# A change to a kernel

A Trainium2 kernel in raw Bass. Each change is traced through the code before it is run; then its result is given, and at the end why.

## The inputs

From the reference program:

~~~python
D_MODEL = 1024
BATCH = 1
SEQ = 512
DEPTH = 1
HEAD_DIM = 64
FOX_HEADS = 8
NSA_HEADS = 8
NSA_KV_HEADS = 2
CMP_BLOCK = 32
CMP_STRIDE = 16
CMP_HIDDEN = 256
SLC_BLOCK = 64
SLC_TOPK = 16
WINDOW = 512
Q_BLOCK = 128
N_GROUPS = 4
EXPERTS_PER_GROUP = 4
N_EXPERTS = N_GROUPS * EXPERTS_PER_GROUP
TOP_K_IN_GROUP = 2
D_EXPERT = 512
RMS_EPS = 1e-6
NEG_INF = -1e30
FORCE_SCORE = 1e4
FOX_W = FOX_HEADS * HEAD_DIM
NSA_W = NSA_HEADS * HEAD_DIM
NSA_KV_W = NSA_KV_HEADS * HEAD_DIM
IN_COLS = (FOX_W, FOX_W, FOX_W, FOX_HEADS,
           NSA_W, NSA_KV_W, NSA_KV_W, NSA_KV_W, NSA_KV_W, NSA_KV_W, NSA_KV_W, 3 * NSA_HEADS,
           D_MODEL, D_MODEL)
D_IN = sum(IN_COLS)
A_HEADS = 8
A_HEAD_DIM = 64
A_WIDTH = A_HEADS * A_HEAD_DIM
DECAY_LORA = 64
ICLR_LORA = 64
DECAY_SCALE = 0.6065306597
GN_EPS = 64e-5
B_HEADS = 8
QK_NOPE_DIM = 64
QK_ROPE_DIM = 32
V_HEAD_DIM = 64
Q_LORA_RANK = 256
KV_LORA_RANK = 128
B_WIDTH = B_HEADS * V_HEAD_DIM
ROPE_THETA = 10000.0
NORM_EPS = 1e-6
def setup_inputs(seed=0):
    out = dict(first_inputs(seed))
    for name, value in second_inputs(seed + 1).items():
        if name != "x":
            out[name + "_2"] = value
    return out
def setup_inputs(seed=0):
    import zlib
    import numpy as np
    out = dict(_drawn_inputs(seed))
    spreads = {}
    factors = {'fox_q_g': 6.794,
     'fox_k_g': 3.632,
     'nsa_q_g': 7.496,
     'nsa_k_g': 5.155,
     'b_router': 8.0,
     'b_gate_2': 23.002,
     'k_k_2': 47.704,
     'gn_bias_2': 57.281,
     'g_q_2': 8.0,
     'g_kv_2': 6.847,
     'w0_2': 3.307,
     'w_decay_up_2': 5.807,
     'w_iclr_up_2': 2.775,
     'k_a_2': 8.0,
     'gn_gain_2': 8.0}
    for name, (base, spread) in spreads.items():
        noise = np.random.default_rng([zlib.crc32(name.encode()), seed]).standard_normal(out[name].shape)
        drawn = base * np.exp(spread * noise) if base else spread * noise
        out[name] = __import__('jax').numpy.asarray(drawn.astype(out[name].dtype))
    for name, factor in factors.items():
        out[name] = (out[name] * factor).astype(out[name].dtype)
    return out
~~~

## The kernel

This version passes the check below. Parts that the changes do not touch are left out, as marked.

~~~python
from contextlib import ExitStack
import numpy as np
import concourse.bass as bass
from concourse import mybir
F32 = mybir.dt.float32
BF16 = mybir.dt.bfloat16
U32 = mybir.dt.uint32
I32 = mybir.dt.int32
ALU = mybir.AluOpType
ACT = mybir.ActivationFunctionType
AX = mybir.AxisListType
EPS = 1e-6
# ... lines 13 to 63 left out
class Eng:
    def __init__(self, eng, own):
        self.eng, self.own, self.n, self.seen = eng, own, 0, {}
# ... lines 67 to 70 left out
    def after(self):
        if self.n:
            self.eng.wait_ge(self.own, self.n)
    def chain(self, f):
        self.after()
        self.n += 1
        return f().then_inc(self.own, 1)
    def count(self, ins):
        self.n += 1
        ins.then_inc(self.own, 1)
class Psum:
# ... lines 82 to 86 left out
    def take(self, pe, ring, key):
        b = self.rings[ring][self.at[ring] % len(self.rings[ring])]
        self.at[ring] += 1
        assert key not in self.table, key
        self.uses[b] += 1
        self.table[key] = (b, self.uses[b])
        if self.uses[b] > 1:
            pe.wait_ge(self.sfree[b], self.uses[b] - 1)
        return self.banks[b]
    def ap(self, key):
        return self.banks[self.table[key][0]]
    def full(self, key):
        return self.sfull[self.table[key][0]]
# ... lines 100 to 107 left out
class Weights:
    def __init__(self, slots, sems):
        self.slots, self.sems, self.count = slots, sems, [0] * len(slots)
        self.table, self.before, self.held, self.ends, self.n = {}, {}, {}, {}, 0
    def plan(self, name, k, cols, loads=1, ring=(0, 1, 2)):
        s = ring[self.n % len(ring)]
        self.n += 1
        self.count[s] += 16 * loads
        self.before[name], self.held[s] = self.held.get(s), name
        v = self.slots[s][:, 0:k * cols].rearrange("p (k n) -> p k n", n=cols)
        self.table[name] = (s, v, self.count[s])
    def ap(self, name):
        return self.table[name][1]
# ... lines 121 to 143 left out
def steps(items, *stages):
    for step in range(len(items) + len(stages) - 1):
        for s, stage in enumerate(stages):
# ... lines 147 to 159 left out
    def take(self, *shape):
        k = int(np.prod(shape))
        assert self.at + k <= self.n, (self.at, k, self.n)
        v = self.t[:, self.at:self.at + k]
        self.at += k
        if len(shape) == 2:
            v = v.rearrange("p (a b) -> p a b", b=shape[1])
        if len(shape) == 3:
            v = v.rearrange("p (a b c) -> p a b c", b=shape[1], c=shape[2])
        return v
# ... lines 170 to 177 left out
def build(nc, a, coff, out, xs_dram, ys_dram):
    with ExitStack() as ctx:
# ... lines 180 to 206 left out
        P = Psum(banks, {"S": (0, 1, 2), "T": (3, 4, 5), "O": (6, 7)},
# ... lines 208 to 287 left out
        mm = pt.matmul
        bar = {"n": 0}
        part = {}
        def barrier(e):
            e.eng.drain().then_inc(s_bar, 1)
            part[e.own.name] = part.get(e.own.name, 0) + 1
            e.wait_ge(s_bar, 4 * part[e.own.name])
# ... lines 295 to 348 left out
        def proj_pe(key, ring, lT, t, nk, w, c0, n):
            s = P.take(pe, ring, key)
            for k in range(nk):
                r = mm(s[:, 0:n], lT[:, k, t * 128:(t + 1) * 128], w[:, k, c0:c0 + n], start=k == 0, stop=k == nk - 1)
# ... lines 353 to 358 left out
        def row_src(name, n):
            src = a[name]
            while len(src.shape) > 1:
                src = src.rearrange("a b -> (a b)") if len(src.shape) == 2 else src.rearrange("a b c -> (a b c)")
            width = src.shape[0] // n
            return width, src.rearrange("(r w) -> r w", w=width)
        def start_sy():
# ... lines 366 to 373 left out
            for i, (name, r, n) in enumerate(rows):
                if i % 2 == 0:
                    width, src = row_src(name, n)
                    nc.sync.dma_start(PR[r:r + n, 0:width], src).then_inc(s_rows[0], 16)
        def start_po():
            po.wait_ge(s_rowz, 1)
            for i, (name, r, n) in enumerate(rows):
                if i % 2 == 1:
                    width, src = row_src(name, n)
                    gt.dma_start(PR[r:r + n, 0:width], src).then_inc(s_rows[1], 16)
# ... lines 384 to 399 left out
        def start_pe():
# ... lines 401 to 403 left out
            s = P.take(pe, "T", "columns")
# ... lines 405 to 409 left out
        class Norm:
# ... lines 411 to 416 left out
            def scale_ac(self, t):
                c = slice(t, t + 1)
                st.activation(self.junk, X[:, t, :], ACT.Square, accum_out=self.ss[:, c]).then_inc(s_square, 1)
                rstd_ac(self.m[:, c], self.y[:, c])
            def scale_ve(self, t, stored=None):
                c = slice(t, t + 1)
# ... lines 423 to 430 left out
            def turn_pe(self, t):
                pe.wait_ge(s_xn, 4 * self.n + t + 1)
                for g in range(2):
                    s = P.take(pe, "T", ("norm", self.tag, t, g))
# ... lines 435 to 449 left out
        class HeadTurn:
# ... lines 451 to 456 left out
            def norm_ac(self, src):
                st.activation(self.sq[self.na % 2], src, ACT.Square).then_inc(s_square, 1)
                self.na += 1
                rstd_ac(self.sm[2], self.sm[3])
            def norm_ve(self, src, free, s, aug, turned):
# ... lines 462 to 471 left out
                r = vt.tensor_tensor(u[:, :, 0:64], src.rearrange("p (h d) -> p h d", d=64), bc(rs, 64), ALU.mult)
# ... lines 473 to 477 left out
            def turn_pe(self, tag, n):
# ... lines 479 to 481 left out
                for g in range(0, self.nh, 4):
                    s = P.take(pe, "T", ("turn", *tag, g))
# ... lines 484 to 495 left out
        for n, x in enumerate(items):
# ... lines 497 to 499 left out
        class Attend:
# ... lines 501 to 505 left out
            def steps_pe(self, tag, qT, kT, V, kd):
                def score(x):
# ... lines 508 to 510 left out
                    mm(s[:, 0:L], qT(h)[0:kd, i * 128:(i + 1) * 128], kT(h)[0:kd, 0:L], start=True, stop=True)
                    mm(s[:, L - 128:L], identb[:, :], causb[:, :], start=False, stop=True,
                       skip_group_check=True).then_inc(P.full(("s", tag, n)), 1)
                def turn(x):
                    i, n = x["i"], x["n"]
                    pe.wait_ge(*P.drained(("s", tag, n)))
                    s = P.take(pe, "T", ("t", tag, n))
                    for j in range(i + 1):
                        r = pt.transpose(s[:, j * 128:(j + 1) * 128], self.p[n % 3][:, j * 128:(j + 1) * 128], ident)
                    r.then_inc(P.full(("t", tag, n)), 1)
                def value(x):
                    i, h, n = x["i"], x["h"], x["n"]
                    o = P.take(pe, "O", ("o", tag, i)) if h == 0 else P.ap(("o", tag, i))
                    pe.wait_ge(*P.drained(("t", tag, n)))
                    for j in range(i + 1):
                        r = mm(o[:, h * 64:(h + 1) * 64], self.pT[n % 3][:, j * 128:(j + 1) * 128], V(h, j),
                               start=j == 0, stop=j == i)
                    if h == 7:
                        r.then_inc(P.full(("o", tag, i)), 1)
                yield from steps(items, score, None, turn, value)
            def steps_ve(self, tag, before, fin):
                def score(x):
                    i, h, n = x["i"], x["h"], x["n"]
                    L = (i + 1) * 128
                    if h == 0 and before is not None:
                        ve.wait_ge(*P.drained(("s", before, 31)))
                    ve.wait_ge(*P.filled(("s", tag, n)))
                    vt.tensor_reduce(self.nm[i][:, h:h + 1], P.ap(("s", tag, n))[:, 0:L], AX.X, ALU.max,
                                     negate=True).then_inc(s_max, 1)
                def turn(x):
                    i, n = x["i"], x["n"]
                    L = (i + 1) * 128
                    ve.wait_ge(*P.filled(("t", tag, n)))
                    vt.tensor_copy(self.pT[n % 3][:, 0:L], P.ap(("t", tag, n))[:, 0:L]).then_inc(
                        P.free(("t", tag, n)), 1)
                def value(x):
                    if x["h"] == 7:
                        ve.wait_ge(*P.filled(("o", tag, x["i"])))
                        fin(x["i"], ("o", tag, x["i"]), self.rs[x["i"]])
                yield from steps(items, score, None, turn, value)
            def steps_ac(self, tag, before):
                def score(x):
                    i, h, n = x["i"], x["h"], x["n"]
                    L = (i + 1) * 128
                    if h == 0 and before is not None:
                        ac.wait_ge(*P.drained(("o", before, i)))
                    ac.wait_ge(*max_h.nxt())
                    st.activation(self.p[n % 3][:, 0:L], P.ap(("s", tag, n))[:, 0:L], ACT.Exp,
                                  bias=self.nm[i][:, h:h + 1],
                                  accum_out=self.rs[i][:, h:h + 1]).then_inc(P.free(("s", tag, n)), 1)
                yield from steps(items, score, None, None, None)
        divided = {}
        def divide_ve(dst, key, rs, ri, gate=None):
            if "key" in divided:
                ve.wait_ge(*P.drained(divided["key"]))
            divided["key"] = key
            ve.chain(lambda: vt.reciprocal(ri, rs))
            if gate is not None:
                ve.chain(lambda: vt.tensor_tensor(ri, ri, gate, ALU.mult))
# ... lines 570 to 577 stand in the diff
        def turn4_ac(key, dst, t, n):
            ac.wait_ge(*P.filled(key))
            st.activation(dst[:, 0:n, t * 128:(t + 1) * 128], P.ap(key)[:, 0:n * 128].rearrange(
                "p (k q) -> p k q", q=128), ACT.Copy).then_inc(P.free(key), 1)
        w1 = a["w_in"][0]
        ar = Place(AR, ARN)
        foxO = ar.take(4, 512)
        nsaO = ar.take(4, 512)
        base1 = ar.at
        qT = ar.take(8, 512)
        kT = ar.take(8, 512)
        fv = ar.take(4, 512)
        gates = small.take(4, 24)
        cum = small.take(4, 8)
        lf = small.take(4, 8)
        tmp8 = small.take(4, 8)
        ncum = small.take(4, 8)
        ones48 = C["ones"][:, 0:8].unsqueeze(2)
        norm1 = Norm("n1", 0, 0, ar.at)
        def fox_v_pe(t):
            norm1.turned(t, pe)
            pe.wait_ge(*W.loaded("fox_v"))
            proj_pe(("fox_v", t), "S", HT, t, 8, W.ap("fox_v"), 0, 512)
            W.last("fox_v", ("fox_v", t))
        def fox_v_ac(t):
            ac.wait_ge(*P.filled(("fox_v", t)))
            st.copy(fv[:, t, :], P.ap(("fox_v", t))).then_inc(P.free(("fox_v", t)), 1)
        def norm1_pe():
            pipe(ALLT, None, norm1.turn_pe, None, lambda t: fox_v_pe(t) if t < 2 else None)
        def norm1_ac():
            def scale(t):
                ac.wait_ge(s_x[t], 16)
                norm1.scale_ac(t)
            pipe(ALLT, scale, None, None, lambda t: fox_v_ac(t) if t < 2 else None)
        def norm1_ve():
            def scale(t):
                ve.wait_ge(s_x[t], 16)
                norm1.scale_ve(t)
            pipe(ALLT, scale, norm1.turn_ve, None, None)
        def forget_pe():
            pe.wait_ge(*W.loaded("gates"))
            for t in ALLT:
                norm1.turned(t, pe)
                proj_pe(("gates", t), "S", HT, t, 8, W.ap("gates"), 0, 32)
            W.last("gates", ("gates", 3))
            fox_v_pe(2)
            pe.wait_ge(s_lf, 1)
            s = P.take(pe, "O", "cum")
            for t in ALLT:
                for j in range(t + 1):
                    r = mm(s[:, t * 8:t * 8 + 8], C["tri"] if j == t else C["ones"], lf[:, j, :],
                           start=j == 0, stop=j == t)
            r.then_inc(P.full("cum"), 1)
        def forget_ve():
            for t in ALLT:
                s = P.ap(("gates", t))
                ve.wait_ge(*P.filled(("gates", t)))
                vt.tensor_tensor(lf[:, t, :], s[:, 0:8], BR[:, 0:8], ALU.add)
                vt.tensor_copy(gates[:, t, :], s[:, 8:32]).then_inc(P.free(("gates", t)), 1)
# ... lines 637 to 722 left out
        def nsa_pe():
# ... lines 724 to 734 left out
            for c in range(2):
                s = P.take(pe, "S", ("nsa_c", c))
                for k in range(8):
                    r = mm(s, wv[:, k, c * 128:(c + 1) * 128], HT[:, k, :], start=k == 0, stop=k == 7)
# ... lines 739 to 778 left out
        def cmp_pe():
            yield 1
            yield 1
            for c, nm_ in enumerate(("k", "v")):
# ... lines 783 to 786 left out
                for j in range(16):
                    r = mm(s[0:62, 0:256], win[c][:, j, :], w1_[:, j, :], start=j == 0, stop=j == 15)
# ... lines 789 to 794 left out
                s = P.take(pe, "T", ("cmp_t", c))
# ... lines 796 to 802 left out
                if c == 0:
                    for hf in range(2):
                        r = mm(s[0:64, 0:64], hidT[:, hf, :], w2_[:, hf, :], start=hf == 0, stop=hf == 1)
# ... lines 806 to 809 left out
                    s = P.take(pe, "T", "kc_t")
                    pt.transpose(s[0:66, 0:64], kcn[0:64, :], ident[0:64, 0:64]).then_inc(P.full("kc_t"), 1)
                else:
                    for g in range(2):
                        for r4 in range(4):
                            for hf in range(2):
                                r = mm(s[32 * r4:32 * r4 + 32, g * 64:g * 64 + 64],
# ... lines 817 to 821 left out
            for i in ALLT:
                pe.wait_ge(*P.drained("kc_t"))
                s = P.take(pe, "S", ("cs", i))
                mm(s[:, 0:256], identb[:, :], mid(cm[:, i, :], 8), start=True, stop=True)
                for h in range(8):
                    r = mm(s[:, h * 32:h * 32 + 32], nq[0:66, h, i * 128:(i + 1) * 128],
                           kcT[0:66, (h // 4) * 32:(h // 4) * 32 + 32], start=False, stop=True, skip_group_check=True)
# ... lines 829 to 831 left out
                s = P.take(pe, "T", ("ct", i))
# ... lines 833 to 839 left out
                for g in range(2):
                    r = mm(s[:, g * 256:(g + 1) * 256], pcT[i % 2][:, g * 128:(g + 1) * 128], vbd[:, g, :],
# ... lines 842 to 844 left out
        def cmp_ac():
            yield 1
            yield 1
            for c, nm_ in enumerate(("k", "v")):
# ... lines 849 to 880 left out
        def cmp_ve():
# ... lines 882 to 890 left out
            for c, nm_ in enumerate(("k", "v")):
# ... lines 892 to 952 left out
        def local_pe():
# ... lines 954 to 958 left out
            for j, tag in enumerate(("slc", "win")):
# ... lines 960 to 976 left out
        mix_n = {x: n for n, x in enumerate(mitems)}
        def merge_pe():
            for t in ALLT:
                turn4_pe(("foT", t), foxO[:, t, :], 4)
                turn4_pe(("noT", t), nsaO[:, t, :], 4)
# ... lines 982 to 984 left out
            def go(x):
# ... lines 986 to 989 left out
                proj_pe(("mu", x), "O", (foT, noT)[b], t, 4, W.ap(("up", c, b)), 0, 512)
                W.last(("gate", c, b), ("mg", x))
                W.last(("up", c, b), ("mu", x))
            def turn(x):
                c, b, t = x
                if b == 1:
                    pe.wait_ge(s_mix, 4 * c + t + 1)
                    turn4_pe(("mt", c, t), mix[:, t, c * 512:(c + 1) * 512], 4)
# ... lines 998 to 1096 left out
        def first_max(dst, src, mx, scr4, sc1):
            ve.chain(lambda: vt.reduce_max(mx, src, AX.X))
            ve.chain(lambda: vt.tensor_tensor(scr4, src, bc(mx, 4), ALU.is_ge))
# ... lines 1100 to 1103 left out
        def route_ve():
# ... lines 1105 to 1160 left out
            for j, (R_, M_) in enumerate(((PO, M1), (PO, M2), (BK, M1), (BK, M2))):
# ... lines 1162 to 1181 left out
        def route_pe():
            pe.wait_ge(s_pick, 1)
            s = P.take(pe, "O", "ranks")
            for t in ALLT:
                for j in range(t + 1):
                    mm(s[:, 16 * t:16 * t + 16], C["stri"] if j == t else C["ones"], MM[:, j, :],
                       start=j == 0, stop=j == t)
            for j in ALLT:
                r = mm(s[:, 64:80], C["ones"], MM[:, j, :], start=j == 0, stop=j == 3)
            r.then_inc(P.full("ranks"), 1)
            s = P.take(pe, "O", "slots")
            for i in range(8):
                pe.wait_ge(s_oneh, i + 1)
                r = mm(s[:, 0:NBLK], ohp[:, i, :], ohb[:, i, :], start=i == 0, stop=i == 7)
# ... lines 1196 to 1204 left out
        def moe_pe():
            def turn(b):
                pe.wait_ge(s_gath[b % 3], 16 * (b // 3 + 1))
                for hf in range(2):
                    s = P.take(pe, "T", ("xt", b, hf))
# ... lines 1210 to 1213 left out
            def gate_up(b):
                for hf in range(2):
                    pe.wait_ge(*P.drained(("xt", b, hf)))
                for n in ("eg", "eu"):
                    pe.wait_ge(*W.loaded((n, b)))
                    s = P.take(pe, "S", (n, b))
                    for k in range(8):
                        r = mm(s, XT[b % 2][:, k, :], W.ap((n, b))[:, k, :], start=k == 0, stop=k == 7)
                    r.then_inc(P.full((n, b)), 1)
                    W.last((n, b), (n, b))
            def down(b):
                pe.wait_ge(*P.drained(("eu", b)))
                s = P.take(pe, "T", ("ht", b))
# ... lines 1227 to 1231 left out
                for c in range(2):
                    s = P.take(pe, "O", ("ey", b, c))
                    for f in range(4):
                        r = mm(s, hT[b % 2][:, f, :], W.ap(("ed", b))[:, f, c * 512:(c + 1) * 512],
# ... lines 1236 to 1293 left out
        def over_sy(ev):
            for b in range(OV):
                if b:
                    sy.eng.wait_ge(s_ovf, ovstep * b)
                for tile, name in ((ov_g, "w_gate"), (ov_u, "w_up"), (ov_d, "w_down")):
                    src = a[name][0][bass.ds(ev[b], 1)].rearrange("a k n -> (a k) n").rearrange(
                        "(k p) n -> p k n", p=128)
                    nc.sync.dma_start(tile, src).then_inc(s_ovd, 16)
# ... lines 1302 to 1310 left out
        def over_pe():
            for b in range(OV):
# ... lines 1313 to 1323 left out
                for i, tile in ((2, ov_g), (3, ov_u)):
                    for k in range(8):
                        r = mm(banks[i], XT0[:, k, :], tile[:, k, :], start=k == 0, stop=k == 7)
# ... lines 1327 to 1332 left out
                for c in range(2):
                    for f in range(4):
                        r = mm(banks[6 + c], hT0[:, f, :], ov_d[:, f, c * 512:(c + 1) * 512], start=f == 0, stop=f == 3)
# ... lines 1336 to 1377 left out
        oA = ar.take(4, 512)
# ... lines 1379 to 1444 left out
        hp = float(np.float32(np.pi / 2))
# ... lines 1446 to 1451 left out
        def rope_ve(dst, src, t, nh, u, sem_out=None):
            cc, s = mid(cosb[:, t, :], nh), mid(sinb[:, t, :], nh)
            vt.tensor_tensor(u[:, 0:nh, 0:16], src[:, :, 16:32], s, ALU.mult)
            vt.tensor_tensor(u[:, 0:nh, 16:32], src[:, :, 0:16], s, ALU.mult)
            vt.tensor_tensor(dst[:, :, 0:16], src[:, :, 0:16], cc, ALU.mult)
            ve.count(vt.tensor_tensor(dst[:, :, 16:32], src[:, :, 16:32], cc, ALU.mult))
# ... lines 1458 to 1527 left out
        def mla_pe():
            for t in ALLT:
                pe.wait_ge(s_lats, t + 1)
                turn4_pe(("cT", t), cb[:, t, :], 3)
            for t in ALLT:
                pe.wait_ge(*P.drained(("cT", t)))
            def project(t):
# ... lines 1535 to 1538 left out
                for hf in range(2):
                    s = P.take(pe, "S", ("ukv", t, hf))
                    mm(s, cT[:, 2, t * 128:(t + 1) * 128], W.ap("ukv")[:, 0, 512 * hf:512 * hf + 512],
# ... lines 1542 to 1544 left out
            def turn(t):
                for i, n in enumerate(("q", "k")):
                    u = qb[(2 * t + i) % 4]
                    pe.wait_ge(s_rope, 2 * t + i + 1)
                    for g in range(2):
                        s = P.take(pe, "T", ("mt", n, t, g))
# ... lines 1551 to 1554 left out
        def mla_ac():
            rstd_ac(mm8, yy8)
            for i, (d_, r_) in enumerate(((sinb, rr), (cosb, rr2))):
# ... lines 1558 to 1613 left out
        feat_at = {n: i for i, n in enumerate(feat_order)}
# ... lines 1615 to 1623 left out
        def feature_pe(name, c0, n):
            pe.wait_ge(*W.loaded(name))
            s = P.take(pe, "S", ("feat", n))
            for k in range(8):
                r = mm(s, W.ap(name)[:, k, c0:c0 + 128], HT[:, k, :], start=k == 0, stop=k == 7)
# ... lines 1629 to 1645 left out
        def features_pe():
# ... lines 1647 to 1651 left out
            for t in ALLT:
                pe.wait_ge(s_ob, t + 1)
                turn4_pe(("obT", t), oB[:, t, :], 4)
# ... lines 1655 to 1658 left out
            for n in range(4):
                for j, p0 in enumerate((0, 64)):
                    s = P.take(pe, "O", ("lora", n, j))
                    mm(s, wl[p0:p0 + 64, n * 128:(n + 1) * 128], wa[p0:p0 + 64, :], start=True,
# ... lines 1663 to 1666 left out
            s = P.take(pe, "O", "key_norms")
            for n in range(4):
                pe.wait_ge(s_ksq, n + 1)
                r = mm(s[0:8, :], hs8[:, n, :], bufs[n % 2], start=n == 0, stop=n == 3)
# ... lines 1671 to 1673 left out
            def chain(n):
# ... lines 1675 to 1678 left out
                s = P.take(pe, "O", ("key_scale", n))
                mm(s, hb8[0:8, n, :], y_, start=True, stop=True).then_inc(P.full(("key_scale", n)), 1)
                pe.wait_ge(s_rk, n + 1)
                s = P.take(pe, "T", ("dia", n))
                for t in ALLT:
                    r = mm(s[:, 2 * t:2 * t + 2], bufs[n % 2][:, t * 128:(t + 1) * 128], sel[:, n, :],
# ... lines 1685 to 1688 left out
        def features_ac():
# ... lines 1690 to 1701 left out
            for n in range(4):
                for j, (col, d_) in enumerate(((37, cumT), (41, aT))):
# ... lines 1704 to 1797 left out
        vTM = aT
# ... lines 1799 to 1801 left out
        beTM, kaTM = xp.take(512), xp.take(512)
# ... lines 1803 to 1808 left out
        Zt = flat(Lp).rearrange("p (h n) -> p h n", n=128)
# ... lines 1810 to 1825 left out
        heads2 = [(n, hp) for n in range(4) for hp in range(2)]
# ... lines 1827 to 1829 left out
        def turn_v_pe():
            for n in range(4):
                s = P.take(pe, "T", ("vt", n))
                for t in ALLT:
                    r = pt.transpose(s[:, t * 128:(t + 1) * 128], vT[:, n, t * 128:(t + 1) * 128], ident)
                r.then_inc(P.full(("vt", n)), 1)
            for n in range(4):
                pe.wait_ge(*P.drained(("vt", n)))
        def turn_v_ac():
            for n in range(4):
                ac.wait_ge(*P.filled(("vt", n)))
                st.copy(vTM[:, :, n * 128:(n + 1) * 128],
                        P.ap(("vt", n)).rearrange("p (t c) -> p t c", c=128)).then_inc(P.free(("vt", n)), 1)
        def chunk_start_po():
            gt.dma_start(gnb[:, 0:512], a["gn_gain_2"].unsqueeze(0).to_broadcast([128, 512])).then_inc(s_gn, 16)
            gt.dma_start(gnb[:, 512:1024], a["gn_bias_2"].unsqueeze(0).to_broadcast([128, 512])).then_inc(s_gn, 16)
            for c in range(2):
                gt.dma_start(bgr[c], bgate[:, 1024 + 512 * c:1536 + 512 * c].to_broadcast([128, 512])).then_inc(
                    s_bg[c], 16)
        def chunk_bias_po(c):
            po.wait_ge(*P.drained(("g2", 1, c, 3)))
            gt.dma_start(bgr[c], bgate[:, 512 * c:512 * c + 512].to_broadcast([128, 512])).then_inc(s_bg[c], 16)
        def inverse_sy():
            for hp in range(2):
                sy.wait_ge(*P.drained(("L", hp)))
            nc.sync.dma_start(Ld.rearrange("(t p) f -> p t f", p=128), Lc).then_inc(s_ld, 16)
            sy.wait_ge(s_ld, 16)
            for h in range(8):
                nc.sync.dma_start(Lp[16 * h:16 * h + 16], blocks_of(Ld, h)).then_inc(s_lp, 16)
        def inverse_po():
            po.wait_ge(s_inv, 31)
            for h in range(8):
                gt.dma_start(blocks_of(Td, h), Tp[16 * h:16 * h + 16]).then_inc(s_td, 16)
            po.wait_ge(s_td, 128)
            gt.dma_start(TTc, Td.rearrange("(t p) f -> p t f", p=128)).then_inc(s_tt, 16)
        def inverse_ve():
            ve.chain(lambda: vt.memset(Tp, 0.0))
            ve.chain(lambda: vt.memset(flat(Tp)[:, 0:1024:33], 1.0))
            ve.wait_ge(s_lp, 128)
            for t0, t1 in rows_of:
                for t in range(t0, t1):
                    tm = tmpT[:, 0:t * t].rearrange("p (j s) -> p j s", s=t)
                    if t > 1:
                        ve.wait_ge(s_inv, t - 1)
                    ve.chain(lambda: vt.tensor_tensor(tm, Tp[:, 0:t, 0:t], mid(Lp[:, t, 0:t], t), ALU.mult))
                    ve.after()
                    vt.reduce_sum(Tp[:, 0:t, t], tm, AX.X).then_inc(s_inv, 1)
                yield 1
        def chunks_pe(ended):
            def ch(x, n, hp, k0, k1):
                return x[64 * hp:64 * hp + 64, n, k0:k1]
            s = [P.take(pe, "T", ("L", hp)) for hp in range(2)]
            for t in ALLT:
                for n in range(4):
                    for i in range(4):
                        for hp in range(2):
                            k0, c0 = 128 * t + 32 * i, 128 * t + 32 * n
                            r = mm(s[hp][32 * i:32 * i + 32, c0:c0 + 32], ch(alT, n, hp, k0, k0 + 32),
                                   ch(beT, n, hp, k0, k0 + 32), start=True, stop=True)
                            if (t, n, i) == (3, 3, 3):
                                r.then_inc(P.full(("L", hp)), 1)
# ... lines 1891 to 1896 stand in the diff
                    s = P.take(pe, "T", (d_, t))
                    for n in range(4):
                        r = pt.transpose(s[:, n * 128:(n + 1) * 128], src[:, n, cs], ident)
                    r.then_inc(P.full((d_, t)), 1)
                yield 1
                s = [P.take(pe, "T", ("akrk", t, hp)) for hp in range(2)]
                for n in range(4):
                    for i in range(4):
                        for j, x in enumerate((alT, rT)):
                            for hp in range(2):
                                k0, c0 = 128 * t + 32 * i, 64 * n + 32 * j
                                r = mm(s[hp][32 * i:32 * i + 32, c0:c0 + 32], ch(kaT, n, hp, k0, k0 + 32),
                                       ch(x, n, hp, k0, k0 + 32), start=True, stop=True)
                                if (n, i, j) == (3, 3, 1):
                                    r.then_inc(P.full(("akrk", t, hp)), 1)
                s = [P.take(pe, "T", ("rb", t, hp)) for hp in range(2)]
                for n in range(4):
                    for hp in range(2):
                        r = mm(s[hp][:, 128 * n:128 * n + 128], ch(beT, n, hp, 128 * t, 128 * t + 128),
                               ch(rT, n, hp, 128 * t, 128 * t + 128), start=True, stop=True)
                        if n == 3:
                            r.then_inc(P.full(("rb", t, hp)), 1)
                yield 1
                pe.wait_ge(s_alp, t + 1)
                s = P.take(pe, "T", ("al", t))
                for n in range(4):
                    r = pt.transpose(s[:, n * 128:(n + 1) * 128], alP[:, n, :], ident)
                r.then_inc(P.full(("al", t)), 1)
                for hp in range(2):
                    pe.wait_ge(*P.drained(("akrk", t, hp)))
                s = P.take(pe, "T", ("akv", t))
                for h in range(8):
                    for i in range(4):
                        q = slice(32 * i, 32 * i + 32)
                        r = mm(s[q, 64 * h:64 * h + 64], AKRK[q, h, 0:32], vTM[q, t, 64 * h:64 * h + 64],
                               start=True, stop=True)
                r.then_inc(P.full(("akv", t)), 1)
                yield 1
                pe.wait_ge(s_tt, 16)
                pe.wait_ge(*P.drained(("al", t)))
                pe.wait_ge(*P.drained(("akv", t)))
                for g in range(2):
                    s = P.take(pe, "T", ("z", t, g))
                    for h in range(4 * g, 4 * g + 4):
                        for i in range(4):
                            q = slice(32 * i, 32 * i + 32)
                            r = mm(s[q, 128 * (h % 4):128 * (h % 4) + 128], TTc[q, t, 32 * h:32 * h + 32],
                                   Bt[q, h, :], start=True, stop=True)
                    r.then_inc(P.full(("z", t, g)), 1)
                yield 1
                for g in range(2):
                    pe.wait_ge(*P.drained(("z", t, g)))
                for hp in range(2):
                    pe.wait_ge(*P.drained(("rb", t, hp)))
                s = P.take(pe, "T", ("q", t))
                for n, hp in heads2:
                    r = mm(s[64 * hp:64 * hp + 64, 128 * n:128 * n + 128], Zt[:, 2 * n + hp, 0:64], RBt[:, 2 * n + hp, :],
# ... lines 1954 to 1967 stand in the diff
                for l, x, w_ in ((RBt, Zt, 0), (AKRK, vTM, 1)):
                    for h in range(8):
                        for i in range(4):
                            q = slice(32 * i, 32 * i + 32)
                            lhs = l[q, h, 32:64] if w_ else l[q, h, q]
# ... lines 1973 to 1978 stand in the diff
                    if b > 0:
                        pe.wait_ge(*P.drained(("r", b - 1)))
                        if i == 0:
                            pe.wait_ge(*P.drained(("q", t)))
                        pe.wait_ge(*P.drained(("m", t, i)))
                        for n in range(4):
                            r = mm(y[q, 128 * n:128 * n + 128], Qt[:, n, 32 * i:32 * i + 32], Rs[(b - 1) % 2][:, n, :],
# ... lines 1986 to 2005 stand in the diff
            for x in Rs:
                gt.memset(x, 0.0).then_inc(s_rz, 1)
            for t in ALLT:
                d4 = drow[:, :, 4 * t:4 * t + 4]
                cs = slice(t * 128, (t + 1) * 128)
                if t in (1, 2):
                    chunk_bias_po(t - 1)
                if t > 0:
                    po.wait_ge(*P.filled(("al", t - 1)))
                gt.tensor_tensor(alP.rearrange("p n (i q) -> p n i q", q=32),
                                 alT[:, :, cs].rearrange("p n (i q) -> p n i q", q=32), bc(d4, 32),
                                 ALU.mult).then_inc(s_alp, 1)
                if t == 0:
                    inverse_po()
                    po.wait_ge(s_tt, 16)
                if t > 0:
                    po.wait_ge(*P.filled(("y", t - 1)))
                    po.wait_ge(*P.filled(("r", 4 * t - 1)))
                gt.tensor_tensor(Qt.rearrange("p n (i q) -> p n i q", q=32),
                                 rT[:, :, cs].rearrange("p n (i q) -> p n i q", q=32), bc(d4, 32),
                                 ALU.mult).then_inc(s_pre, 1)
                for i in range(4):
                    gt.tensor_tensor(Mt[:, i], mid(C["eye64"], 4), bc(drow[:, :, 4 * t + i], 64),
                                     ALU.mult).then_inc(s_pre, 1)
        def chunks_ac(ended):
            for hp in range(2):
                ac.wait_ge(*P.filled(("L", hp)))
                st.copy(Lc.rearrange("p t (n two s) -> p (t n) two s", two=2, s=32)[:, :, hp, :],
                        P.ap(("L", hp)).rearrange("p (t s) -> p t s", s=32)).then_inc(P.free(("L", hp)), 1)
            yield 1
            for _ in rows_of:
                yield 1
            for t in ALLT:
                for nm_, d_ in (("be", beTM), ("ka", kaTM)):
                    ac.wait_ge(*P.filled((nm_, t)))
                    if t > 0:
                        ac.wait_ge(*P.filled(("r", 4 * t - 1)))
                    st.copy(d_, P.ap((nm_, t))).then_inc(P.free((nm_, t)), 1)
                yield 1
                yield 1
                if t > 0:
                    ac.wait_ge(*P.filled(("z", t - 1, 1)))
                ac.wait_ge(*P.filled(("al", t)))
                st.copy(Bt[:, :, 0:64], v8(P.ap(("al", t)))).then_inc(P.free(("al", t)), 1)
                ac.wait_ge(*P.filled(("akv", t)))
                st.copy(Bt[:, :, 64:128], v8(P.ap(("akv", t)))).then_inc(P.free(("akv", t)), 1)
                yield 1
                ac.wait_ge(s_tt, 16)
                if t > 0:
                    ac.wait_ge(*P.filled(("r", 4 * t - 1)))
                for g in range(2):
                    ac.wait_ge(*P.filled(("z", t, g)))
                    st.copy(Zt[:, 4 * g:4 * g + 4, :],
                            P.ap(("z", t, g)).rearrange("p (h n) -> p h n", n=128)).then_inc(P.free(("z", t, g)), 1)
                yield 1
                yield 1
                yield 1
                for i in range(4):
                    b = 4 * t + i
# ... lines 2065 to 2073 left out
                    for hp in range(2):
                        k = slice(64 * hp, 64 * hp + 64)
# ... lines 2076 to 2083 left out
        def chunks_ve(ended):
            yield 1
            yield from inverse_ve()
            for t in ALLT:
# ... lines 2088 to 2116 left out
                y = v8(YB)
                ve.wait_ge(*P.drained(("y", t)))
                ve.chain(lambda: vt.reduce_sum(mu8, y, AX.X))
                ve.chain(lambda: vt.tensor_scalar(mu8, mu8, 1.0 / 64, None, ALU.mult))
                ve.after()
                vt.tensor_tensor(y, y, bc(mu8, 64), ALU.subtract).then_inc(s_yc, 1)
                ve.wait_ge(*square_h.nxt())
                ve.chain(lambda: vt.reduce_sum(va8, v8(YQ), AX.X))
                ve.after()
                rstd_ve(rs8c, va8, 64, m8, y8, 1.0, GN_EPS)
                ve.wait_ge(s_gn, 32)
                ve.chain(lambda: vt.tensor_tensor(y, y, bc(rs8c, 64), ALU.mult))
                ve.chain(lambda: vt.tensor_tensor(YB, YB, gnb[:, 0:512], ALU.mult))
                ve.chain(lambda: vt.tensor_tensor(YB, YB, gnb[:, 512:1024], ALU.add))
                ve.chain(lambda: vt.tensor_tensor(v8(YQ), v8(vTM[:, t, :]), bc(dia[:, t, :], 64), ALU.mult))
                ve.chain(lambda: vt.tensor_tensor(YB, YB, YQ, ALU.add))
                ve.wait_ge(*P.drained(("za", t)))
                ve.after()
                vt.tensor_tensor(oA[:, t, :], oA[:, t, :], YB, ALU.mult).then_inc(s_out2, 1)
                ended[t] = True
                yield 1
        def gate_pe(br, c, t):
            pe.wait_ge(*W.loaded(("gate2", c, br)))
            s = P.take(pe, "O", ("g2", br, c, t))
            for k in range(8):
                r = mm(s, HT[:, k, t * 128:(t + 1) * 128], W.ap(("gate2", c, br))[:, k, :], start=k == 0, stop=k == 7)
                if k == 7:
                    r.then_inc(P.full(("g2", br, c, t)), 1)
                    W.last(("gate2", c, br), ("g2", br, c, t))
                if k % 2:
                    yield 1
        def up_pe(br, c, t, lT, w, name):
            pe.wait_ge(*W.loaded(name))
            s = P.take(pe, "O", ("u2", br, c, t))
            for k in range(4):
                r = mm(s, lT[:, k, t * 128:(t + 1) * 128], w[:, k, :], start=k == 0, stop=k == 3)
                if k == 3:
                    r.then_inc(P.full(("u2", br, c, t)), 1)
                    W.last(name, ("u2", br, c, t))
                if k % 2:
                    yield 1
        def dense_pe(ended):
            pe.wait_ge(*W.loaded("z_a"))
            for t in ALLT:
                s = P.take(pe, "O", ("za", t))
                for k in range(8):
                    r = mm(s, HT[:, k, t * 128:(t + 1) * 128], W.ap("z_a")[:, k, :], start=k == 0, stop=k == 7)
                    if k == 7:
                        r.then_inc(P.full(("za", t)), 1)
                    if k % 2:
                        yield 1
            W.last("z_a", ("za", 3))
            for c in range(2):
                for t in ALLT:
                    yield from gate_pe(1, c, t)
                    yield from up_pe(1, c, t, oBT, W.ap(("up2", c, 1)), ("up2", c, 1))
            for t in ALLT:
                for c in range(2):
                    yield from gate_pe(0, c, t)
# ... lines 2176 to 2182 stand in the diff
                    yield from up_pe(0, c, t, oAT, W.ap("up2a")[:, :, 512 * c:512 * c + 512], "up2a")
        gate_n = {}
        for br in (1, 0):
            for x in ([(c, t) for c in range(2) for t in ALLT] if br else [(c, t) for t in ALLT for c in range(2)]):
                gate_n[(br, *x)] = len(gate_n)
        def gate_ac(br, c, t):
            yield 1
            yield 1
            yield 1
            ac.wait_ge(*P.drained(("g2", br, c, t)))
            z = sgr[gate_n[(br, c, t)] % 2]
            st.activation(z, z, ACT.Sigmoid).then_inc(s_sig2, 1)
            yield 1
        def dense_ac(ended):
            for t in ALLT:
                yield 1
                yield 1
                yield 1
                ac.wait_ge(*P.filled(("za", t)))
                st.activation(oA[:, t, :], P.ap(("za", t)), ACT.Silu).then_inc(P.free(("za", t)), 1)
                yield 1
            for c in range(2):
                for t in ALLT:
                    yield from gate_ac(1, c, t)
                    yield 1
                    yield 1
            for t in ALLT:
                for c in range(2):
                    yield from gate_ac(0, c, t)
                while t not in ended:
                    yield 1
                turn4_ac(("oAt", t), oAT, t, 4)
                yield 1
                for c in range(2):
                    yield 1
                    yield 1
        def gate_ve(br, c, t):
            yield 1
            yield 1
            yield 1
            ve.wait_ge(s_bg[c], 16 if br else 32)
            ve.wait_ge(*P.filled(("g2", br, c, t)))
            vt.tensor_tensor(sgr[gate_n[(br, c, t)] % 2], P.ap(("g2", br, c, t)), bgr[c],
                             ALU.add).then_inc(P.free(("g2", br, c, t)), 1)
            yield 1
        def up_ve(br, c, t):
            yield 1
            key, n = ("u2", br, c, t), gate_n[(br, c, t)]
            m, z = mx[:, t, c * 512:(c + 1) * 512], sgr[n % 2]
            ve.wait_ge(*P.filled(key))
            ve.wait_ge(s_sig2, n + 1)
            if br == 1:
                vt.tensor_tensor(m, P.ap(key), z, ALU.mult).then_inc(P.free(key), 1)
            else:
                if n > 8:
                    ve.wait_ge(s_mix2, n - 8)
                vt.tensor_tensor(yb1, P.ap(key), z, ALU.mult).then_inc(P.free(key), 1)
                ve.wait_ge(*P.drained(key))
                ve.wait_ge(*P.drained(("u2", 1, c, t)))
                vt.tensor_tensor(m, m, yb1, ALU.add).then_inc(s_mix2, 1)
# ... lines 2243 to 2267 left out
        def last_pe():
            for c in range(2):
                for t in ALLT:
                    pe.wait_ge(s_mix2, 8)
                    turn4_pe(("mxt", c, t), mx[:, t, c * 512:(c + 1) * 512], 4)
# ... lines 2273 to 2279 left out
        def last_ac():
# ... lines 2281 to 2283 left out
            for c in range(2):
                for t in ALLT:
                    ac.wait_ge(*P.filled(("wo2", c, t)))
                    st.copy(yo[:, t, c * 512:(c + 1) * 512], P.ap(("wo2", c, t))).then_inc(P.free(("wo2", c, t)), 1)
                    if c == 1:
                        q = slice(t, t + 1)
# ... lines 2290 to 2293 left out
        def last_ve():
            for t in ALLT:
                q = slice(t, t + 1)
# ... lines 2297 to 2366 left out
        def load(name, src):
            if W.old(name) is not None:
                sy.wait_ge(*P.filled(W.old(name)))
            nc.sync.dma_start(W.ap(name), src).then_inc(W.sem(name), 16)
        def experts_in(name, b):
            return a[name][0, b].rearrange("(k p) n -> p k n", p=128)
        def sync_first():
# ... lines 2374 to 2380 left out
            for c in range(2):
                for b, up in enumerate(("w_fox_up", "w_nsa_up")):
# ... lines 2383 to 2474 left out
        bars = part[po.own.name]
# ... lines 2476 to 2502 left out
    for key, arr in arrays.items():
# ... lines 2504 to 2510 left out
~~~

## The check

Each version is built for the chip and then run in the instruction-level simulator with its race detector on. The run must end, and the outputs must be finite and agree with the reference within bounds. A version can fail by a data race, a semaphore race, a deadlock, NaN or inf, wrong values, a read of memory that it has not written, or a refusal by the build. The simulator fills memory that was never written with NaN and refuses most reads of bytes that still belong to an earlier tile.

## Change 1, to the kernel above

~~~diff
--- before.py
+++ after.py
@@ -570,8 +570,8 @@
             ve.after()
             vt.tensor_tensor(dst.rearrange("p (h d) -> p h d", d=64), P.ap(key).rearrange("p (h d) -> p h d", d=64),
                              bc(ri, 64), ALU.mult).then_inc(P.free(key), 1)
-        def turn4_pe(key, src, n):
-            s = P.take(pe, "T", key)
+        def turn4_pe(key, src, n, ring="T"):
+            s = P.take(pe, ring, key)
             for j in range(n):
                 r = pt.transpose(s[:, j * 128:(j + 1) * 128], src[:, j * 128:(j + 1) * 128], ident)
             r.then_inc(P.full(key), 1)
@@ -1891,6 +1891,17 @@
             yield 1
             for _ in rows_of:
                 yield 1
+            def own(t, group):
+                s = {i: P.take(pe, "T", ("r", 4 * t + i)) for i in group}
+                for j, (l, x) in enumerate(((beTM, Zt), (kaTM, vTM))):
+                    for n, hp in heads2:
+                        for i in group:
+                            q, h = slice(32 * i, 32 * i + 32), 2 * n + hp
+                            rhs = x[q, t, 64 * h:64 * h + 64] if j else x[q, h, 64:128]
+                            r = mm(s[i][64 * hp:64 * hp + 64, 64 * n:64 * n + 64], l[q, 64 * h:64 * h + 64], rhs,
+                                   start=j == 0 and n == 0, stop=True, skip_group_check=True)
+                            if 4 * t + i == 0 and (j, n, hp) == (1, 3, 1):
+                                r.then_inc(P.full(("r", 0)), 1)
             for t in ALLT:
                 cs = slice(t * 128, (t + 1) * 128)
                 for src, d_ in ((beT, "be"), (kaT, "ka")):
@@ -1954,14 +1965,15 @@
                            start=True, stop=True)
                 r.then_inc(P.full(("q", t)), 1)
                 pe.wait_ge(*P.drained(("be", t)))
-                for i in range(4):
-                    s = P.take(pe, "T", ("m", t, i))
-                    q = slice(32 * i, 32 * i + 32)
+                for group in ((0, 1, 2), (3,)):
+                    s = {i: P.take(pe, "T", ("m", t, i)) for i in group}
                     for n, hp in heads2:
-                        h = 2 * n + hp
-                        r = mm(s[64 * hp:64 * hp + 64, 64 * n:64 * n + 64], Zt[q, h, 0:64], beTM[q, 64 * h:64 * h + 64],
-                               start=True, stop=True)
-                    r.then_inc(P.full(("m", t, i)), 1)
+                        for i in group:
+                            q, h = slice(32 * i, 32 * i + 32), 2 * n + hp
+                            r = mm(s[i][64 * hp:64 * hp + 64, 64 * n:64 * n + 64], Zt[q, h, 0:64],
+                                   beTM[q, 64 * h:64 * h + 64], start=True, stop=True)
+                            if (n, hp) == (3, 1):
+                                r.then_inc(P.full(("m", t, i)), 1)
                 yield 1
                 pe.wait_ge(*P.drained(("ka", t)))
                 y = P.take(pe, "S", ("y", t))
@@ -1973,6 +1985,7 @@
                             rhs = x[q, t, 64 * h:64 * h + 64] if w_ else x[q, h, 64:128]
                             r = mm(y[q, 64 * h:64 * h + 64], lhs, rhs, start=w_ == 0 and h == 0, stop=True,
                                    skip_group_check=True)
+                own(t, (0, 1, 2))
                 yield 1
                 for i in range(4):
                     q, b = slice(32 * i, 32 * i + 32), 4 * t + i
@@ -1986,20 +1999,16 @@
                                    start=False, stop=True, skip_group_check=True)
                     if i == 3:
                         r.then_inc(P.full(("y", t)), 1)
-                    s = P.take(pe, "T", ("r", b))
-                    for j, (l, x) in enumerate(((beTM, Zt), (kaTM, vTM))):
-                        for n, hp in heads2:
-                            k, h = slice(64 * hp, 64 * hp + 64), 2 * n + hp
-                            rhs = x[q, t, 64 * h:64 * h + 64] if j else x[q, h, 64:128]
-                            r = mm(s[k, 64 * n:64 * n + 64], l[q, 64 * h:64 * h + 64], rhs, start=j == 0 and n == 0,
-                                   stop=True, skip_group_check=True)
+                    s = P.ap(("r", b))
                     if b > 0:
                         for n, hp in heads2:
                             k = slice(64 * hp, 64 * hp + 64)
                             r = mm(s[k, 64 * n:64 * n + 64], Mt[k, i, n, :], Rs[(b - 1) % 2][k, n, k],
                                    start=False, stop=True, skip_group_check=True)
-                    r.then_inc(P.full(("r", b)), 1)
+                        r.then_inc(P.full(("r", b)), 1)
                     yield 1
+                    if i == 0:
+                        own(t, (3,))
                 ended[t] = True
                 yield 1
         def chunks_po():
@@ -2176,7 +2185,7 @@
                 while t not in ended:
                     yield 1
                 pe.wait_ge(s_out2, t + 1)
-                turn4_pe(("oAt", t), oA[:, t, :], 4)
+                turn4_pe(("oAt", t), oA[:, t, :], 4, "O")
                 yield 1
                 pe.wait_ge(*P.drained(("oAt", t)))
                 for c in range(2):
~~~

### Trace

1. Hunks in order.
- `turn4_pe` gains `ring="T"`; old callers keep ring T.
- `own(t, group)` is new. It takes T banks for `("r", 4t+i)`, reads `beTM`, `Zt`, `kaTM`, `vTM`, and increments `P.full(("r", 0))` only for b = 0.
- The m products become groups (0,1,2) and (3,), with i innermost.
- `own(t, (0, 1, 2))` follows the first y products.
- The loop over i looks up `P.ap(("r", b))`. The increment of `P.full(("r", b))` moves under `if b > 0`, and `own(t, (3,))` follows the yield of i = 0.
- The `oAt` transpose takes from ring O, banks 6 and 7.

2. T rotation within one t. The takes are be, ka, akrk×2, rb×2, al, akv, z0, z1, q, m0, m1, m2, m3, r0, r1, r2, r3: 19 takes. The order of keys is the same before and after. Name the banks x, y, w from z0: z0=x, z1=y, q=w, m0=x, m1=y, m2=w, m3=x, r0=y, r1=w, r2=x, r3=y. So three r tiles held open occupy three distinct banks, and r3 returns to r0's bank.

3. Does taking m0, m1, m2 before any m matmul block? The takes wait for z0, z1 and q drained. The z drains were already waited for above by `pe.wait_ge(*P.drained(("z", t, g)))`. q is filled by `r.then_inc(P.full(("q", t)), 1)` before these takes. Its drain is in left-out lines. The old code also waited for q at the m2 take, though with m0 and m1 filled by then. A cycle needs a drainer that handles m0 ahead of q, and no printed line shows that. m3 waits for m0 drained, and m0 gets its increment at (n, hp) = (3, 1) before that take. All four m fills are single increments.

4. Does `own(t, (0, 1, 2))` wait for something that only later PE work releases? Its takes wait for m1, m2 and m3 drained. All four m tiles are filled by then. The addend `Mt` comes from gpsimd, whose waits for t > 0 are `("y", t - 1)` and `("r", 4 * t - 1)`, both past. The old code reached the m2 wait after r0 was filled and the m3 wait after r1. A drainer interleaving m2 or m3 behind r0 would therefore have worked before and would hang now. The drain of m is in left-out lines of `chunks_ac` or `chunks_ve`. The printed `chunks_ac` drains no m in the step of q and m, and its loop over i has unseen lines. The printed code gives no such order; this remains a residual risk.

5. r0 at t = 0. The 16 matmuls for i = 0 end at (j, n, hp) = (1, 3, 1), where `P.full(("r", 0))` is incremented. In the i loop b = 0 skips the increment, so the fill is counted once. At t = 0, i = 1, the Rs matmuls end with one increment for r1. At b = 6 and b = 15 the same line gives one each. `own` for i = 3 at t = 0 has 4t+i = 3, so it adds none. No fill is doubled or lost.

6. `own(t, (3,))` comes after i = 0. Its take waits for r0 of this chunk drained. For t = 2 that is r8, whose increment is issued before the yield. The next iteration, b = 9, already waits `P.drained(("r", 8))`, so the new wait asks nothing additional. It runs before i = 3 looks up `P.ap(("r", 11))`, so the key exists, and other streams use it only later.

7. Accumulation bits. In each r bank, n = 0 with hp = 0 starts and clears quadrants 0 and 1; hp = 1 clears quadrants 2 and 3. The n = 1..3 matmuls find clear bits and overwrite. j = 1 adds, then the Rs products add. Could the interleaving clear a neighbour? The Trainium skill's PSUM page confines a clear to one bank and the written quadrants, and each i has its own bank. y is in ring S. Nothing else starts in an r bank before its drain.

8. Row tiles. The inner loop over i uses rows 32i, which are different row tiles. That page makes two row tiles writing the same bank and quadrant at once a collision. Here i = 0, 1, 2 go to three banks, in both m and r. The 64-row Rs products now follow the 32-row products into each bank at a greater distance; formerly they came right after. For r3 the own products come before the whole of i = 1 and i = 2. No new same-bank pair arises.

9. Earlier reads. `beTM` is covered by the wait on `("be", t)`, `kaTM` by the wait on `("ka", t)` ahead of y, `Zt` by the z waits, and `vTM` by the drains of `vt`. Overwrites: the scalar engine waits `P.filled(("r", 4 * t - 1))` before writing `beTM`, `kaTM` and `Zt`. All own matmuls of the previous chunk precede that final r fill on PE, and the Trainium skill's tensor page says matmuls complete in program order. `RBt` and `AKRK` are not read by `own`.

10. Rs buffers. A drain of r(b) writes `Rs[b % 2]`, whose last readers are in step b−1. Those precede the fill of r(b), since that fill is attached to step b's last Rs matmul. For r0 there is no earlier reader. r1 and r2, though partly computed, are not filled early, so no drain starts too soon.

11. `oAt` in ring O. Would it have been a problem in T? It can fall inside chunk t+1, between held r tiles, so moving it keeps T private to the chunks. Per t, ring O now takes g2(0,0,t), g2(0,1,t), oAt, u2(0,0,t), u2(0,1,t). oAt waits for g2(0,0,t) drained, which the vector engine does in `gate_ve`, staged with the earlier gate. u2(0,0,t) waits for g2(0,1,t), likewise earlier. u2(0,1,t) waits for oAt, and PE already waits `P.drained(("oAt", t))`. The next g2 pair waits for the two u2 tiles, whose `up_ve` needs only fills and `s_sig2`. No cycle appears.

12. Semaphores on banks 6 and 7. Increments come from vector and scalar, but each next use begins after PE waited for the previous drain, so they are ordered. `turn4_ac` and the later waits resolve bank and count through the key. The transpose writes 512 columns, one bank, as in T; `P.ap` picks bank 6 or 7 without a fixed index. T banks already serve transposes and matmuls alike, so the operands keep their form.

13. Weighing. The riskiest new access is holding three r tiles open while `own(t, (3,))` reuses r0's bank; it closes through the take's `pe.wait_ge(self.sfree[b], self.uses[b] - 1)` placed after r0's fill. The early waits for m2 and m3 rest on unseen drain order, which leaves a small chance of deadlock. Nothing in the printed lines shows a fault, so the forecast is a pass.

Verdict before the run: it passes the check (chance of passing: 87 in 100).

### Result

The version passed the check. It also gave the right result on a Trainium2 chip.

## Why change 1 passed

A near version deadlocked:

~~~text
DeadlockException: Deadlock detected!
simulate(): machine quiescent with 20 timeline(s) still parked — deadlock:
  core 0 I-10534: parked on SemWait { wait: SyncWait { sync_type: semaphore, id: 111, ant_name: Some("bank6_full"), wait_mode: sem_ge_imm, wait_value: Some(56), wait_reg: None }, receive_overhead_ns: 11 }
  core 0 I-10753: parked on SemWait { wait: SyncWait { sync_type: semaphore, id: 140, ant_name: Some("stage_ends"), wait_mode: sem_ge_imm, wait_value: Some(28), wait_reg: None }, receive_overhead_ns: 8 }
[cut]
~~~

From that version to this one:

~~~diff
--- before.py
+++ after.py
@@ -571,6 +571,6 @@
             vt.tensor_tensor(dst.rearrange("p (h d) -> p h d", d=64), P.ap(key).rearrange("p (h d) -> p h d", d=64),
                              bc(ri, 64), ALU.mult).then_inc(P.free(key), 1)
-        def turn4_pe(key, src, n):
-            s = P.take(pe, "T", key)
+        def turn4_pe(key, src, n, ring="T"):
+            s = P.take(pe, ring, key)
             for j in range(n):
                 r = pt.transpose(s[:, j * 128:(j + 1) * 128], src[:, j * 128:(j + 1) * 128], ident)
@@ -2186,5 +2186,5 @@
                     yield 1
                 pe.wait_ge(s_out2, t + 1)
-                turn4_pe(("oAt", t), oA[:, t, :], 4)
+                turn4_pe(("oAt", t), oA[:, t, :], 4, "O")
                 yield 1
                 pe.wait_ge(*P.drained(("oAt", t)))
~~~

It could most easily break while `own(t, (0, 1, 2))` holds all three banks of ring T. For b > 0 those tiles get their fill only in the later loop over i, at `r.then_inc(P.full(("r", b)), 1)`, and yields lie between. `dense_pe` issues on the same PE queue during those yields.

In the near version `oAt` also took from T. Taken right after `own(t, (0, 1, 2))`, it reuses r0's bank, and `pe.wait_ge(self.sfree[b], self.uses[b] - 1)` waits for r0 drained. That drain needs a fill that PE issues only behind this wait. Taken at the yield of i = 0, it gets r0's bank, by then filled, but it pushes r3 onto r1's bank, and the take in `own(t, (3,))` then waits for r1, also unfilled. The old loop took and filled each r tile before yielding, which protected the same `oAt` line.

`turn4_pe(("oAt", t), oA[:, t, :], 4, "O")` removes the wait: ring O holds only gate and up tiles there, each filled before the next O take. The message shows a wait for `bank6_full` of 56. Bank 6 belongs to ring O, so this is likely a consumer of a dense product queued behind PE's stuck wait; PE's own wait is not in the printed part. The rule, no slot wait on PE ahead of PE's own fill, comes from the code.

The trace in hindsight. The forecast was right. Step 11 decided it: it saw that `oAt` can fall "between held r tiles", but never followed the take in T to PE waiting on its own later fill, and step 13 ranked r3's reuse of r0's bank as riskiest instead. Step 11 is false in "`up_ve` needs only fills and `s_sig2`": for branch 0 with n > 8 it also waits `ve.wait_ge(s_mix2, n - 8)` before freeing the tile. At n = 9 that needs 1, given by n = 8 on the same engine, so no cycle follows. Step 4's list of gpsimd waits for t > 0 is incomplete: `chunks_po` also waits `P.filled(("al", t - 1))`, and at t = 1 and 2 `chunk_bias_po` waits `P.drained(("g2", 1, c, 3))`, a tile of `dense_pe`, before `Mt` is written. The counts of 19 takes and the bank rotation hold. Steps 3 and 4 rested on left-out drains of q and m; the pass settles that they do not block this build. Step 10 relied on unseen Rs writes.

To carry over. When a change takes several ring slots early and fills them after a yield, list every other take from that ring that the same queue can issue in between, and check that none waits for a drain whose fill lies behind it.
